# A change to a kernel

A Trainium2 kernel in raw Bass. Each change is traced through the code before it is run; then its result is given, and at the end why.

## The inputs

From the reference program:

~~~python
D_MODEL = 2048
BATCH = 1
SEQ = 256
DEPTH = 1
MIX_WIDTH = D_MODEL
ATT_WIDTH = MIX_WIDTH // 2
HGRN_WIDTH = MIX_WIDTH - ATT_WIDTH
HEAD_DIM = 128
N_ATT_HEADS = ATT_WIDTH // HEAD_DIM
N_KV_GROUPS = 2
HEADS_PER_GROUP = N_ATT_HEADS // N_KV_GROUPS
KV_WIDTH = N_KV_GROUPS * HEAD_DIM
CMP_BLOCK = 32
CMP_STRIDE = 16
SEL_BLOCK = 64
N_SEL = 16
WINDOW = 512
Q_BLOCK = 64
FORCE_BONUS = 1.0e4
ROPE_THETA = 10000.0
HGRN_HEAD_DIM = 128
N_HGRN_HEADS = HGRN_WIDTH // HGRN_HEAD_DIM
HGRN_CHUNK = 64
N_EXPERT_GROUPS = 4
EXPERTS_PER_GROUP = 8
N_EXPERTS = N_EXPERT_GROUPS * EXPERTS_PER_GROUP
EXPERT_TOP_K = 2
D_EXPERT = 512
IN_COLS = ATT_WIDTH + 6 * KV_WIDTH + 3 * N_ATT_HEADS + 4 * HGRN_WIDTH
EPS = 1e-6
kernel_name = 'hybrid_nsa_hgrn2_hmoe_block'
_drawn_inputs = setup_inputs
def setup_inputs(seed: int = 0) -> dict:
    key = jax.random.key(seed)
    ks = jax.random.split(key, 32)
    f32 = jnp.float32
    def nrm(k, shape, scale):
        return jax.random.normal(k, shape, f32) * scale
    L, D = DEPTH, D_MODEL
    offset = jax.random.randint(ks[2], (BATCH, 1), 0, 1024, dtype=jnp.int32)
    return {
        'x': nrm(ks[0], (BATCH, SEQ, D), 1.0),
        'c': nrm(ks[1], (BATCH, D), 1.0),
        'positions': offset + jnp.arange(SEQ, dtype=jnp.int32)[None, :],
        'w_ada': nrm(ks[3], (L, D, 6 * D), 0.5 * D ** -0.5),
        'b_ada': nrm(ks[4], (L, 6 * D), 0.02),
        'g_pre_mix': 1.0 + nrm(ks[5], (L, D), 0.05),
        'g_post_mix': 1.0 + nrm(ks[6], (L, D), 0.05),
        'g_pre_ffn': 1.0 + nrm(ks[7], (L, D), 0.05),
        'g_post_ffn': 1.0 + nrm(ks[8], (L, D), 0.05),
        'w_in': nrm(ks[9], (L, D, IN_COLS), D ** -0.5),
        'w_out': nrm(ks[10], (L, MIX_WIDTH, D), MIX_WIDTH ** -0.5),
        'cmp_pe_k': nrm(ks[11], (L, CMP_BLOCK, HEAD_DIM), 0.02),
        'cmp_w1_k': nrm(ks[12], (L, CMP_BLOCK * HEAD_DIM, HEAD_DIM), (CMP_BLOCK * HEAD_DIM) ** -0.5),
        'cmp_w2_k': nrm(ks[13], (L, HEAD_DIM, HEAD_DIM), HEAD_DIM ** -0.5),
        'cmp_pe_v': nrm(ks[14], (L, CMP_BLOCK, HEAD_DIM), 0.02),
        'cmp_w1_v': nrm(ks[15], (L, CMP_BLOCK * HEAD_DIM, HEAD_DIM), (CMP_BLOCK * HEAD_DIM) ** -0.5),
        'cmp_w2_v': nrm(ks[16], (L, HEAD_DIM, HEAD_DIM), HEAD_DIM ** -0.5),
        'hgrn_lb_logits': nrm(ks[17], (L + 1, HGRN_WIDTH), 0.5),
        'hgrn_g_norm': 1.0 + nrm(ks[18], (L, HGRN_WIDTH), 0.05),
        'w_group': nrm(ks[19], (L, D, N_EXPERT_GROUPS), D ** -0.5),
        'b_group': nrm(ks[20], (L, N_EXPERT_GROUPS), 0.01),
        'w_router': nrm(ks[21], (L, D, N_EXPERTS), D ** -0.5),
        'b_router': nrm(ks[22], (L, N_EXPERTS), 0.01),
        'w_gate': nrm(ks[23], (L, N_EXPERT_GROUPS, EXPERTS_PER_GROUP, D, D_EXPERT), D ** -0.5),
        'w_up': nrm(ks[24], (L, N_EXPERT_GROUPS, EXPERTS_PER_GROUP, D, D_EXPERT), D ** -0.5),
        'w_down': nrm(ks[25], (L, N_EXPERT_GROUPS, EXPERTS_PER_GROUP, D_EXPERT, D), D_EXPERT ** -0.5),
    }
def setup_inputs(seed=0):
    import zlib
    import numpy as np
    out = dict(_drawn_inputs(seed))
    spreads = {}
    factors = {'g_post_ffn': 3.885,
     'cmp_pe_k': 64.0,
     'cmp_pe_v': 8.0,
     'b_group': 3.158,
     'b_router': 6.414}
    for name, (base, spread) in spreads.items():
        noise = np.random.default_rng([zlib.crc32(name.encode()), seed]).standard_normal(out[name].shape)
        drawn = base * np.exp(spread * noise) if base else spread * noise
        out[name] = jnp.asarray(drawn.astype(out[name].dtype))
    for name, factor in factors.items():
        out[name] = (out[name] * factor).astype(out[name].dtype)
    return out
~~~

## The kernel

This version passes the check below. Parts that the changes do not touch are left out, as marked.

~~~python
from contextlib import ExitStack
import numpy as np
import concourse.bass as bass
from concourse import mybir
ALU = mybir.AluOpType
ACT = mybir.ActivationFunctionType
AX = mybir.AxisListType.X
F32 = mybir.dt.float32
I32 = mybir.dt.int32
U32 = mybir.dt.uint32
P = 128
D = 2048
S = 256
TT = S // P
# ... lines 15 to 20 left out
BLK = 512
# ... lines 22 to 34 left out
COL_V_SLC, COL_HQ, COL_HI = 1792, 2584, 4632
COL_GATES = 2560
N_GATES = 3 * NH
TQ, TKC, TVC, THQ, THF, TKS, TKW = 0, 8, 10, 12, 20, 28, 30
LEVELS = [128, 64, 32, 16, 8, 4, 2, 1]
ROPE_TILES = [(TKC, 5), (0, 1), (2, 2), (4, 3), (6, 4), (TKS, 7), (TKW, 9)]
REC_AFTER = {1: (0, 0), 2: (0, 4), 4: (1, 0), 5: (1, 4)}
OUT_BANKS = [(3, 4), (5, 6), (0, 1), (2, 7)]
# ... lines 43 to 52 stand in the diff
    [("first", q, 1) for q in range(4)] + ["w1k", ("HGb", 1), ("out", 1, 1), ("out", 3, 1)],
]
TRANSFERS = [[2 if name[0] == "head" else 1 for name in names] for names in SLOT_LOADS]
PLACE = {name: (slot, n) for slot, names in enumerate(SLOT_LOADS) for n, name in enumerate(names)}
HEAD_TILES = 14
HEAD_COL = 2840
C_ID, C_NEG, C_UP, C_LEV, C_CNEG, C_C01, C_IOTA, C_SUM, C_INVF = 0, 128, 256, 384, 576, 608, 640, 704, 864
C_TWO, C_COLS = 865, 901
# ... lines 61 to 73 left out
    for tt in range(TT):
# ... lines 75 to 116 left out
def block_kernel(nc, a, out):
    late_sums = nc.dram_tensor("late_sums", [4 * KT, P], F32, kind="Internal").ap()
    late_rows = nc.dram_tensor("late_rows", [4 * KT, P], F32, kind="Internal").ap()
    with ExitStack() as ctx:
# ... lines 121 to 132 left out
        def wait(eng, name, n=1):
            if name in STAGE_OF:
                name, n = STAGE_OF[name]
            eng.wait_ge(sig(name).sem, n)
# ... lines 137 to 143 left out
        RT = sb("RT", [P, 32, 256])
# ... lines 145 to 149 left out
        wide = sb("wide", [P, 2 * BLK])
        part = wide[:, 0:BLK]
# ... lines 152 to 171 left out
        silf = wide[:, BLK:2 * BLK]
# ... lines 173 to 182 left out
        w2 = RG[:, 1, 1024:1280].rearrange("p (v o) -> p v o", v=2)
        cmph = RG[:, 1, 1280:1600].rearrange("p (v o) -> p v o", v=2)
        vc4 = RG[:, 1, 1600:1856].rearrange("p (g o) -> p g o", g=KVG)
        kcT = RG[:, 1, 1856:1888].rearrange("p (g c) -> p g c", g=KVG)
        row_sum, row_bias, row_gain, row_one = (RG[:, 1, 1024 + P * n:1024 + P * (n + 1)] for n in range(4))
        gnorm = RG[:, 1, 0:1024]
        htok = RN[:, 1024:5120].rearrange("p (i t c) -> p i t c", i=4, t=TT)
        kT = RG[:, 0, :].rearrange("p (h t) -> p h t", h=NH)
# ... lines 191 to 198 stand in the diff
        squares = RT[:, THF:THF + NH, :].rearrange("p h t -> p (h t)")
        y = RH[:, :].rearrange("p (t d) -> p t d", t=TT)
        x_stage = RT[:, THF:THF + NH, :].rearrange("p h t -> p (h t)")
        y_square, x2_square = RN[:, 1024:1024 + BLK], RN[:, 3072:3072 + D]
        router_s = RN[:, 1536:2112].rearrange("p (k c) -> p k c", k=KT)
        router_a = RN[:, 2112:2752].rearrange("p (k c) -> p k c", k=KT)
        bias_sum, bias40, bias_diag = RN[:, 2752:2788], RN[:, 2800:2840], RN[0:36, 2848:2884]
        x2T = RT[:, 0:KT, :]
        h2T = x2T
        ysum = RT[:, KT:2 * KT, :].rearrange("p a b -> p (a b)").rearrange("p (t d) -> p t d", t=TT)
# ... lines 209 to 220 left out
        AHEAD = [blocks_of(RT[:, KT:2 * KT, :].rearrange("p a b -> p (a b)")), blocks_of(RH[:, :]),
                 blocks_of(RT[:, 0:KT, :].rearrange("p a b -> p (a b)"))]
# ... lines 223 to 225 left out
        bank = [ctx.enter_context(nc.psum_tensor(f"bank{i}", [P, BLK], F32)) for i in range(8)]
# ... lines 227 to 247 left out
        def _(sp):
# ... lines 249 to 253 left out
            ada, win, wout = a["w_ada"], a["w_in"], a["w_out"]
            ada_k = ada.rearrange("(k p) c -> p k c", p=P)
# ... lines 256 to 258 left out
            def head(q, r):
                s, n = PLACE[("head", q, r)]
                if n:
                    sp.wait_ge(sig(f"freed{s}").sem, n)
                for m in range(2):
                    sp.dma_start(rows_of(("head", q, r), 4, 2 * BLK)[:, :, m * BLK:(m + 1) * BLK],
# ... lines 265 to 267 left out
            def block_half(name, h):
                c0 = {"S0": 0, "S1": 512, "S2": 1024, "S3": 1536, "S4": 2048, "HIa": COL_HI, "HIb": COL_HI + 512,
                      "HGa": COL_HI + 1024, "HGb": COL_HI + 1536}[name]
                send((name, h), win_k[:, 8 * h:8 * h + 8, c0:c0 + BLK])
            def late(n):
                w, r = n // 4, n % 4
                send(("ada", n), ada_k[:, 4 * r:4 * r + 4, 2 * D + 1024 * w:2 * D + 1024 * (w + 1)])
            def out_half(n, h):
                send(("out", n, h), wout.rearrange("(k p) c -> p k c", p=P)[:, 8 * h:8 * h + 8, BLK * n:BLK * (n + 1)])
            head(0, 0)
            wait(sp, "small_loads_sent", 1)
            for q in range(4):
                for r in range(4):
                    if q or r:
                        head(q, r)
                for h in range(2):
                    first(q, h)
            send("hq", win_k[:, :, COL_HQ:COL_HQ + 2 * P])
            block_half("S0", 0)
# ... lines 287 to 348 stand in the diff
            def expert_halves(e):
                g, u, d = (w[bass.ds(e, 1)].rearrange("o p x -> p (o x)") for w in (wg, wu, wd))
# ... lines 351 to 357 stand in the diff
            wait(sp, "rows_sent", 16 * 8)
            wait(sp, "x_permuted1")
            ahead = [w.rearrange("p k c -> p (k c)") for w in AHEAD]
            sp.dma_start(ahead[0], expert_halves(1)[0]).then_inc(sig("ahead_landed0").sem, 16)
            wait(sp, "x2_ready", 8)
            sp.dma_start(ahead[1], expert_halves(1)[1]).then_inc(sig("ahead_landed1").sem, 16)
            wait(sp, "logits1")
            sp.dma_start(ahead[2], expert_halves(1)[2]).then_inc(sig("ahead_landed2").sem, 16)
# ... lines 366 to 394 left out
        def _(pe):
# ... lines 396 to 409 left out
            def first_mod(rs):
                for r in rs:
                    landed(pe, ("head", 0, r))
                    w = rows_of(("head", 0, r), 4, 2 * BLK)
# ... lines 414 to 417 left out
                    free(last, ("head", 0, r))
            def head_columns(q):
# ... lines 420 to 428 left out
                for j in range(8):
                    last = mm(bank[7][:, j:j + 1], wide[:, j * P:(j + 1) * P], ones[:, 0:1], start=True, stop=True)
                last.then_inc(sig("column_sums").sem, 1)
            def late_row(w, out):
                pe.wait_ge(sig("part_ready").sem, 4 + w + 1)
                for j in range(4):
                    last = mm(out[32 * j:32 * j + 32, :], ones[:, 0:32], late_sum[w][:, j * S:(j + 1) * S], start=True, stop=True,
                              skip_group_check=True)
                last.then_inc(sig("late_sums").sem, 1)
# ... lines 438 to 467 left out
            landed(pe, "hq")
            for k in range(KT):
                for m in range(2):
                    last = mm(bank[3][:, m * S:(m + 1) * S], rows_of("hq", KT, 2 * P)[:, k, m * P:(m + 1) * P], hT[:, k, :],
# ... lines 472 to 478 left out
            free(last, "hq")
# ... lines 480 to 503 left out
            def token_steps(name, ks):
                for k in ks:
# ... lines 506 to 508 left out
                    for tt in range(TT):
                        hk = hT[:, k, tt * P:(tt + 1) * P]
                        if name == "HIb" and 11 <= k < 15:
                            for h in range(4 * (k - 11), 4 * (k - 11) + 4)[2 * tt:2 * tt + 2]:
                                th = h // NH, h % NH
                                score = mm(bank[3][:, h * 16:(h + 1) * 16], RT[:, TQ + th[1], th[0] * P:(th[0] + 1) * P],
# ... lines 515 to 520 left out
            def level(n):
# ... lines 522 to 549 left out
                else:
                    for h in range(NH):
                        for tt in range(TT):
                            for q in range(4):
                                t0 = tt * P + q * 32
                                kk = kT[:, h, t0:t0 + 32] if s == 0 else zh[:, h, t0:t0 + 32]
                                qq = RT[:, THQ + h, t0:t0 + 32] if s == 0 else zh[:, h, t0:t0 + 32]
                                last = mm(bank[4 + n % 2][32 * q:32 * q + 32, (tt * NH + h) * 32:(tt * NH + h + 1) * 32],
                                          kk, qq, start=True, stop=True, skip_group_check=True)
                last.then_inc(sig("products").sem, 1)
            low, high = range(0, 8), range(8, 16)
            wait(pe, "head_taken", 6)
            feature_steps("S0", low)
            feature_steps("S0", high)
            level(0)
# ... lines 565 to 591 stand in the diff
            for v, name in enumerate(("w1k", "w1v")):
                landed(pe, name)
                wait(pe, "blocks_ready", v + 1)
                blkv = blocks[:, v * 1024:(v + 1) * 1024].rearrange("p (q c) -> p q c", q=CMP_LEN)
                for r in range(8):
                    for j in range(4):
                        q = 4 * r + j
                        last = mm(bank[3][32 * j:32 * j + 32, v * P:(v + 1) * P], blkv[:, q, :], rows_of(name, CMP_LEN, P)[:, q, :],
# ... lines 600 to 614 left out
            inc(last, "cmp_out")
            token_steps("HIb", range(7, 11))
            wait(pe, "roped", 5)
            wait(pe, "kc_ready")
            wait(pe, "vc_ready")
            token_steps("HIb", range(11, KT))
            wait(pe, "decay_ready")
# ... lines 622 to 628 stand in the diff
                    for jt in range(tt + 1):
                        aT = at[:, h, tt * P:(tt + 1) * P] if jt == 0 else at[:, h, S:S + P]
                        last = mm(o, aT, htok[:, h // 4, jt, (h % 4) * P:(h % 4 + 1) * P], start=jt == 0, stop=jt == tt)
            inc(last, "rec")
            def scores(h):
                g = h // 4
                for br, tk in enumerate((TKS, TKW)):
# ... lines 636 to 640 left out
                    for tt in range(TT):
                        c0, n = (0, P) if tt == 0 else (P, 2 * P)
                        last = mm(bank[b][:, c0:c0 + n], RT[:, TQ + h, tt * P:(tt + 1) * P], RT[:, tk + g, 0:n], start=True, stop=True)
# ... lines 644 to 665 left out
            def gate_steps(unit, ks):
# ... lines 667 to 669 left out
                for k in ks:
                    if k % 8 == 0:
                        landed(pe, (name, k // 8))
                    last = mm(bank[2][:, :], hT[:, k, tt * P:(tt + 1) * P], rows_of((name, k // 8), 8, BLK)[:, k % 8, :],
                              start=k == 0, stop=k == KT - 1)
                if tt == 1:
                    free(last, (name, ks[-1] // 8))
# ... lines 677 to 683 stand in the diff
            for g in range(KVG):
                for tt in range(TT):
                    last = tr(bank[1][:, (2 * g + tt) * P:(2 * g + tt + 1) * P], pcp[:, tt, g * P:(g + 1) * P], ident)
            inc(last, "pcT")
            wait(pe, "pcT_copied")
            for h in range(NH):
# ... lines 690 to 701 stand in the diff
            def mixed(k):
                return RT[:, TQ + k, :] if k < NH else RT[:, THQ + k - NH, :]
            def out_steps(n, h, tts=(0, 1)):
                landed(pe, ("out", n, h))
                for tt in tts:
                    for k in range(8 * h, 8 * h + 8):
                        if n == 0 and h == 0:
# ... lines 709 to 716 left out
            def x2_transposed(tt):
                for c in range(4):
# ... lines 719 to 725 left out
                    if tt == 1 and c == 2:
                        wait(pe, "y_copied", 7)
# ... lines 728 to 731 left out
            def logits(tt):
                if tt == 0:
                    wait(pe, "y_copied", 6)
# ... lines 735 to 740 left out
                        wait(pe, "x2T_dve", c - 1)
                    for k in range(4 * c, 4 * c + 4):
                        last = mm(bank[2][:, 64 * tt:64 * tt + 40], x2T[:, k, tt * P:(tt + 1) * P], router_a[:, k, :],
                                  start=k == 0, stop=k == KT - 1)
                inc(last, f"logits{tt}")
            wait(pe, "exps", 2 * NH)
            wait(pe, "probsT_copied1", NH)
# ... lines 748 to 756 stand in the diff
                    for j in range(2):
                        h = 2 * m + j
                        last = tr(bank[OUT_BANKS[2 + tt][m // 2]][:, (m % 2) * 256 + j * P:(m % 2) * 256 + (j + 1) * P],
                                  orec[:, tt, h * P:(h + 1) * P], ident)
# ... lines 761 to 774 stand in the diff
            wait(pe, "y_copied", 4)
# ... lines 776 to 788 stand in the diff
            last = mm(bank[3][:, 32:64], cst[:, C_UP:C_UP + P], sel[:, 1, :], start=False, stop=True)
            inc(last, "ranks")
            def gather_part(n, m):
                if m >= 3:
                    pe.wait_ge(sig("gathered_used").sem, (n - 1) * 4 + 1)
                elif not isinstance(n, int):
                    pe.wait_ge(sig("gathered_used").sem, (n - 1) * 4)
# ... lines 796 to 808 left out
            wait(pe, "y_copied", 8)
# ... lines 810 to 923 left out
        def _(act):
# ... lines 925 to 945 left out
            used(act, ("head", 0, 3))
            do(fn(wide[:, 0:BLK], bank[5][:, :], ACT.Copy), sig("shift_row"))
# ... lines 948 to 962 left out
            for b in range(4):
                do(fn(RT[:, THF + 2 * b:THF + 2 * b + 2, :], bank[3 + b][:, :], ACT.Sigmoid), sig("head_taken"))
            for b in range(3):
                do(fn(RT[:, THQ + 2 + 2 * b:THQ + 4 + 2 * b, :], bank[b][:, :], ACT.Silu), sig("head_taken"))
            fT = RT[:, THF:THF + NH, :]
            wait(act, "forget_ready")
            do(fn(fT, fT, ACT.Ln), sig("forget_log"))
            used(act, "hq")
            do(fn(RT[:, THQ:THQ + 2, :], bank[3][:, :], ACT.Silu), sig("hq_taken"))
            wait(act, "gates_sum")
            do(fn(gts[:, :, :], bank[7][:, 256:320].rearrange("p (t c) -> p t c", t=TT)[:, :, 0:N_GATES], ACT.Sigmoid), sig("gates_ready"))
            def send_row(w, src):
                wait(act, "late_sums", w + 1)
                do(fn(late_sum[w][:, 0:S], src, ACT.Copy), sig("rows_taken"))
                settle()
                if w:
                    wait(act, "rows_sent", 16 * w)
                act.dma_start(late_sums[8 * w:8 * w + 8, :].rearrange("(j a) p -> j (a p)", j=4), late_sum[w][0:P:32, 0:S])\
                    .then_inc(sig("rows_sent").sem, 16)
            def decay(n):
                wait(act, "spans", n + 1)
                do(fn(z, z, ACT.Exp), sig("decays"))
            def take(name, half_, dst):
                if half_ == 0:
                    used(act, (name, 1))
                do(fn(dst, bank[PAIR[name][half_]][:, :], ACT.Copy), sig("block_taken"))
            decay(0)
# ... lines 990 to 995 stand in the diff
            decay(3)
# ... lines 997 to 1011 stand in the diff
                wait(act, "products_used", 8 + n % 2)
                if n >= 2:
                    wait(act, "roped_mul", n - 1)
                for half_, other in ((slice(0, 64), slice(64, P)), (slice(64, P), slice(0, 64))):
                    do(fn(bank[5 - n % 2][half_, :].rearrange("p (a t) -> p a t", a=2), RT[other, c0:c0 + 2, :], ACT.Copy),
                       sig("turned") if half_.start else None)
            for n in range(5):
                turn(n)
            take("HIa", 0, htok[:, 0, 0, :])
            take("HIa", 1, htok[:, 0, 1, :])
# ... lines 1022 to 1040 left out
                        c0, n = (0, P) if tt == 0 else (P, 2 * P)
                        s0 = 24 + 12 * (h % 2) + 2 * br + tt
                        do(fn(probs[:, h % 2, br, c0:c0 + n], bank[b][:, c0:c0 + n], ACT.Exp, bias=st[:, s0:s0 + 1],
                              scale=SCALE, accum_out=st[:, s0 + 4:s0 + 5]), sig("exps") if tt else None)
            def gate_taken(unit):
                name, tt = ("HGa", "HGb")[unit // 2], unit % 2
                if tt == 0:
                    wait(act, "gate_full", unit // 2 + 1)
# ... lines 1049 to 1062 stand in the diff
                    do(fn(RT[:, TQ + h - 1, :], bank[0][:, 0:S], ACT.Copy), sig("oT_copied"))
                wait(act, "probsT0", h + 1)
                do(fn(probsT[:, h % 2, 0, :], bank[1][:, 0:384], ACT.Copy), sig("probsT_copied0"))
                if h in REC_AFTER:
                    t, h0 = REC_AFTER[h]
                    wait(act, f"rec_taken{t}", 2)
                    for j in range(h0, h0 + 4):
                        n = t * NH + j
                        do(fn(squares[:, n * P:(n + 1) * P], orec[:, t, j * P:(j + 1) * P], ACT.Square, accum_out=st[:, n:n + 1]),
                           sig("rec_squares") if n == 15 else None)
            wait(act, "oT", NH)
            do(fn(RT[:, TQ + NH - 1, :], bank[0][:, 0:S], ACT.Copy), sig("oT_copied"))
            settle()
# ... lines 1076 to 1082 stand in the diff
                      bank[OUT_BANKS[2 + tt][0]][:, :].rearrange("p (h t) -> p h t", h=4), ACT.Copy), sig("recT_copied"))
            for tt in range(TT):
                wait(act, f"x_again{tt}", 16)
                do(fn(by_rows(x_t[:, tt, :]), in_rows(x_stage), ACT.Copy), sig(f"x_permuted{tt}"))
            do(fn(st[:, 43:44], ones[:, 0:1], ACT.Sqrt))
            def y_squares(n, tt):
                if tt == 0:
                    wait(act, "y_half", n + 1)
                else:
                    used(act, ("out", n, 1))
                do(fn(y_square, bank[OUT_BANKS[n][tt]][:, :], ACT.Square, accum_out=st[:, 20 + 4 * tt + n:21 + 4 * tt + n]), sig("y_squares"))
                settle()
            def second_norm(tt):
                wait(act, f"y_var{tt}")
                do(fn(st[:, 2 + tt:3 + tt], st[:, 2 + tt:3 + tt], ACT.Sqrt), sig(f"y_sd{tt}"))
            def x2T_copies(tt, cs):
                for c in cs:
                    wait(act, "x2_T", 4 * tt + c + 1)
                    do(fn(x2T[:, 4 * c:4 * c + 4, tt * P:(tt + 1) * P],
                          bank[([5, 6, 0, 5, 6, 0, 1, 5])[4 * tt + c]][:, :].rearrange("p (k t) -> p k t", k=4), ACT.Copy), sig("x2T_act"))
            def x2_squares(tt):
                wait(act, "x2_ready", 4 * tt + 4)
# ... lines 1105 to 1121 stand in the diff
            x2T_copies(1, range(2))
            x2_squares(1)
            wait(act, "group_shift")
            for tt in range(TT):
                do(fn(rt[:, 208 + 4 * tt:212 + 4 * tt], lg[tt][:, 0:NGRP], ACT.Exp, bias=rt[:, 216 + tt:217 + tt],
                      accum_out=rt[:, 218 + tt:219 + tt]))
            do(fn(rt[:, 220:222], rt[:, 220:222], ACT.Exp), sig("route_exp"))
            act.sem_inc(sig("rows_copied").sem, 1)
# ... lines 1130 to 1164 left out
        def _(pool):
# ... lines 1166 to 1187 left out
            wait(pool, "rows_sent", 16 * 2)
# ... lines 1189 to 1211 left out
            wait(pool, "rows_sent", 16 * 6)
# ... lines 1213 to 1225 left out
            wait(pool, "rows_sent", 16 * 8)
# ... lines 1227 to 1242 left out
        def _(dve):
# ... lines 1244 to 1252 left out
            def head_quarter(q, r):
                if r == 0 and q > 0:
                    wait(dve, "column_sums", q)
                landed(dve, ("head", q, r))
                w = rows_of(("head", q, r), 4, 2 * BLK)
                for k in range(4):
                    c = silv[:, 4 * r + k:4 * r + k + 1]
                    if r == 0 and k == 0:
                        ins = ts(wide[:, :], w[:, k, :], c, None, ALU.mult)
                    else:
                        ins = stt(wide[:, :], w[:, k, :], c, wide[:, :], ALU.mult, ALU.add)
                    if k < 3:
                        step(ins)
                    else:
                        free(ins, ("head", q, r))
                        used(dve, ("head", q, r))
                if r == 3:
                    dve.sem_inc(sig("part_ready").sem, 1)
            def wide_quarter(n):
                w_, r = n // 4, n % 4
                acc_w = late_sum[w_]
                if r == 0 and w_ == 0:
                    wait(dve, "column_sums", 4)
                if r == 0 and w_ >= 2:
                    wait(dve, "rows_sent", 16 * (w_ - 1))
                landed(dve, ("ada", n))
                w = rows_of(("ada", n), 4, 2 * BLK)
                for k in range(4):
                    c = silv[:, 4 * r + k:4 * r + k + 1]
                    if r == 0 and k == 0:
                        ins = ts(acc_w, w[:, k, :], c, None, ALU.mult)
                    else:
                        ins = stt(acc_w, w[:, k, :], c, acc_w, ALU.mult, ALU.add)
                    if k < 3:
                        step(ins)
                    else:
                        free(ins, ("ada", n))
                        used(dve, ("ada", n))
                if r == 3:
                    dve.sem_inc(sig("part_ready").sem, 1)
# ... lines 1293 to 1312 left out
            used(dve, ("head", 0, 3))
            do(v.tensor_copy(wide[:, BLK:2 * BLK], bank[6][:, :]), sig("part_ready"))
# ... lines 1315 to 1350 left out
            fT = RT[:, THF:THF + NH, :]
# ... lines 1352 to 1357 left out
            wide_quarter(0)
# ... lines 1359 to 1365 left out
            qflat = RT[:, THQ:THQ + NH, :].rearrange("p h t -> p (h t)")
# ... lines 1367 to 1405 left out
                    c0 = C_LEV + 32 * (n - 3)
                    mask = cst[:, c0:c0 + 32].rearrange("p (o i) -> p o i", o=1).broadcast_to([P, 16, 32])
                    src = bank[4 + n % 2][:, :].rearrange("p (m i) -> p m i", m=16)
                    dst = (acc if n == 3 else acc_new).rearrange("p (m i) -> p m i", m=16)
                    step(tt_op(dst, src, mask, ALU.mult), "products_used")
                    if n > 3:
                        step(tt_op(acc, acc, acc_new, ALU.add))
            spans(0)
# ... lines 1414 to 1426 stand in the diff
                    c0 = tt * S + 32 * q
                    do(v.tensor_copy(at[32 * q:32 * q + 32, :, c0:c0 + 32],
                                     acc[32 * q:32 * q + 32, tt * 256:(tt + 1) * 256].rearrange("p (h i) -> p h i", h=NH)),
                       sig("decay_ready") if tt and q == 3 else None)
            wait(dve, "trig")
            sin2, cos2 = (w[:, :].rearrange("p (o t) -> p o t", o=1).broadcast_to([P, 2, S]) for w in (sinT, cosT))
            def rope(n):
                c0, taken = ROPE_TILES[n]
# ... lines 1435 to 1438 left out
                step(tt_op(RT[:, c0:c0 + 2, :], RT[:, c0:c0 + 2, :], cos2, ALU.mult))
                step(tt_op(RT[:, c0:c0 + 2, :], RT[:, c0:c0 + 2, :], tmp, ALU.add), "roped")
            rope(0)
            wait(dve, "block_taken", 6)
            wait(dve, "rows_sent", 16 * 2)
            for w, (src, pe0) in enumerate(((TKC, V_PEK), (TVC, V_PEV))):
                dst = blocks[:, w * 1024:(w + 1) * 1024].rearrange("p (q g c) -> p q g c", q=CMP_LEN, g=KVG)
                step(v.memset(dst[:, :, :, NC_CMP:16], 0.0))
                for g in range(KVG):
                    strided = RT[:, src + g, :].rearrange("p (c q) -> p q c", q=CMP_STRIDE)
                    for hf in range(2):
                        pos = vec[:, 1, pe0 + 16 * hf:pe0 + 16 * hf + 16].rearrange("p (q o) -> p q o", o=1)\
                            .broadcast_to([P, CMP_STRIDE, NC_CMP])
# ... lines 1452 to 1470 stand in the diff
            def per_block(c0):
                return cst[:, c0:c0 + 32].rearrange("p (t o c) -> p t o c", t=TT, o=1).broadcast_to([P, TT, NH, 16])
            def bcast(col):
                return st[:, col:col + 16].rearrange("p (n o) -> p n o", o=1).broadcast_to([P, 16, 16])
            step(tt_op(cs, bank[3][:, 0:256].rearrange("p (t h c) -> p t h c", t=TT, h=NH), per_block(C_CNEG), ALU.add), "cmp_masked")
            step(v.reduce_max(st[:, 48:64], cs2, AX))
            step(tt_op(cs2, cs2, bcast(48), ALU.subtract), "pc_shifted")
            wait(dve, "pc_exp")
            step(tt_op(cs, cs, per_block(C_C01), ALU.mult))
            step(v.reduce_sum(st[:, 48:64], cs2, AX))
            step(ts(st[:, 48:64], st[:, 48:64], 1e-30, None, ALU.max))
            step(v.reciprocal(st[:, 48:64], st[:, 48:64]))
            wait(dve, "gates_ready")
            step(tt_op(st[:, 48:64].rearrange("p (t h) -> p t h", t=TT), st[:, 48:64].rearrange("p (t h) -> p t h", t=TT),
# ... lines 1485 to 1491 stand in the diff
            def maxima(h):
                s0 = 24 + 12 * (h % 2)
                future = cst[:, C_NEG:C_NEG + P].rearrange("p (o j) -> p o j", o=1).broadcast_to([P, 2, P])
                for br in range(2):
                    wait(dve, "scores", 2 * h + br + 1)
                    diagonal = bank[3 + 2 * (h % 2) + br][:, 0:3 * P].rearrange("p (c j) -> p c j", c=3)[:, 0:3:2, :]
                    do(tt_op(diagonal, diagonal, future, ALU.add))
                settle()
# ... lines 1500 to 1509 left out
            for h in range(NH):
# ... lines 1511 to 1513 left out
                step(tt_op(st[:, s0 + 8:s0 + 12].rearrange("p (b t) -> p b t", b=2), st[:, s0 + 8:s0 + 12].rearrange("p (b t) -> p b t", b=2),
                           gts[:, :, 3 * h + 1:3 * h + 3].rearrange("p t b -> p b t"), ALU.mult))
                for br in range(2):
                    for tt in range(TT):
                        c0, n = (0, P) if tt == 0 else (P, 2 * P)
                        w = probs[:, h % 2, br, c0:c0 + n]
                        do(ts(w, w, st[:, s0 + 8 + 2 * br + tt:s0 + 9 + 2 * br + tt], None, ALU.mult), sig("probs") if tt else None)
                if h + 1 < NH:
# ... lines 1522 to 1528 stand in the diff
            wait(dve, "g_silu")
            for tt in range(TT):
                g_t = htok[:, 2:4, tt, :]
                do(tt_op(g_t, g_t, gnorm.rearrange("p (i c) -> p i c", i=2), ALU.mult))
            wait(dve, "rec_sd")
            step(v.reciprocal(st[:, 0:16], st[:, 0:16]))
            for tt in range(TT):
                for h in range(NH):
# ... lines 1537 to 1550 stand in the diff
                do(tt_op(by_rows(y[:, tt, :])[:, :, q].rearrange("p b q -> p q b"),
                         bank[OUT_BANKS[n][tt]][:, :].rearrange("p (q b) -> p q b", b=KB),
                         RG[:, 0, n * BLK:(n + 1) * BLK].rearrange("p (q b) -> p q b", b=KB), ALU.mult), sig("y_copied"))
# ... lines 1554 to 1565 stand in the diff
            def over_columns(w, n):
                return w.rearrange("p (k o) -> p k o", o=1).broadcast_to([P, KT, n])
            do(tt_op(router_s, wrt[:, :, 0:36], over_columns(aff[:, 3, :], 36), ALU.mult))
            step(v.memset(router_a, 0.0))
            do(tt_op(router_a[:, :, 0:NGRP], wrt[:, :, 0:NGRP], over_columns(aff[:, 2, :], NGRP), ALU.mult))
            do(tt_op(router_a[:, :, 8:40], wrt[:, :, NGRP:36], over_columns(aff[:, 2, :], NE), ALU.mult))
            do(ts(bias_diag, ident[0:36, 0:36], brt[:, 0:1], None, ALU.mult))
            step(v.reduce_sum(bias_sum, router_s.rearrange("p k c -> p c k"), AX), "router_folded")
            def first_norm(tt):
                wait(dve, "y_squares", 6 + 2 * tt)
# ... lines 1576 to 1794 left out
~~~

## The check

Each version is built for the chip and then run in the instruction-level simulator with its race detector on. The run must end, and the outputs must be finite and agree with the reference within bounds. A version can fail by a data race, a semaphore race, a deadlock, NaN or inf, wrong values, a read of memory that it has not written, or a refusal by the build. The simulator fills memory that was never written with NaN and refuses most reads of bytes that still belong to an earlier tile. The race detector takes semaphore waits and drains, with what follows from them, as order. Queue order serves between TensorE's matmuls and transposes, except in the row-tile case below; on another engine it does not order a compute instruction's write after an earlier compute instruction's read, whatever the distance. It also counts as data races, when nothing orders them, two engines on one PSUM bank and 32-partition quadrant, reads included; two matmuls from different row tiles of one tiling mode into one bank and quadrant; and two Pool instructions in which different Q7 cores both read or both write the same 16 partitions, the cores being counted from each operand's start partition. A wait on an engine's compute instruction covers its earlier compute instructions. Most reads of SBUF or PSUM bytes last written under another tensor's name are refused, padding included.

## Change 1, to the kernel above

~~~diff
--- before.py
+++ after.py
@@ -43,10 +43,10 @@
 PAIR = {"S0": (0, 1), "S1": (2, 7), "S2": (0, 1), "S3": (2, 7), "S4": (0, 1), "HIa": (2, 7), "HIb": (0, 1)}
 HALVES = [(name, h) for name in ("S0", "S1", "S2", "S3", "S4", "HIa", "HIb", "HGa") for h in range(2)]
 SLOT_LOADS = [
-    [("head", q, 0) for q in range(4)] + ["hq"] + [("ada", n) for n in range(1, 8, 2)] + ["w1v"]
-    + [("ada", n) for n in range(11, 32, 2)],
-    [("head", q, 1) for q in range(4)] + [("ada", n) for n in range(0, 9, 2)] + [("ada", 9)]
-    + [("ada", n) for n in range(10, 32, 2)],
+    [("head", q, 0) for q in range(4)] + ["hq"] + [("ada", n) for n in range(1, 12, 2)] + ["w1v"]
+    + [("ada", n) for n in range(15, 32, 2)],
+    [("head", q, 1) for q in range(4)] + [("ada", n) for n in range(0, 13, 2)] + [("ada", 13)]
+    + [("ada", n) for n in range(14, 32, 2)],
     [("head", q, 2) for q in range(4)] + HALVES[0::2] + [("out", 0, 0), ("out", 2, 0)],
     [("head", q, 3) for q in range(4)] + HALVES[1::2] + [("out", 1, 0), ("out", 2, 1)],
     [("first", q, 0) for q in range(4)] + [("HGb", 0), ("out", 0, 1), ("out", 3, 0)],
@@ -191,8 +191,8 @@
         slot4, z = (ring[:, s, :, :].rearrange("p a b -> p (a b)") for s in (4, 5))
         at = RX[:, 0:3072].rearrange("p (h c) -> p h c", h=NH)
         acc, acc_new, blocks = slot4[:, 0:512], slot4[:, 512:1024], slot4[:, 1024:3072]
-        late_sum = [wide[:, :], slot4[:, 1024:2048], wide[:, :], RT[:, TKC:TKC + 4, :].rearrange("p h t -> p (h t)")] \
-            + 2 * [wide[:, :], RT[:, TKS:TKS + 4, :].rearrange("p h t -> p (h t)")]
+        late_sum = [wide[:, :], slot4[:, 1024:2048], wide[:, :], RT[:, THF:THF + 4, :].rearrange("p h t -> p (h t)")] \
+            + 2 * [wide[:, :], RT[:, TKC:TKC + 4, :].rearrange("p h t -> p (h t)")]
         cpart, cmps = slot4[:, 3072:3328], slot4[:, 3328:3584]
         z = z[:, 0:2048]
         orec = RG[:, 0, :].rearrange("p (t c) -> p t c", t=TT)
@@ -287,62 +287,64 @@
             late(0)
             block_half("S0", 1)
             late(1)
+            late(2)
             block_half("S1", 0)
-            late(2)
+            late(3)
             block_half("S1", 1)
-            late(3)
+            late(4)
             block_half("S2", 0)
-            late(4)
+            late(5)
             block_half("S2", 1)
-            late(5)
+            late(6)
             block_half("S3", 0)
-            late(6)
+            late(7)
             block_half("S3", 1)
-            late(7)
+            late(8)
             block_half("S4", 0)
-            late(8)
+            late(9)
             block_half("S4", 1)
+            late(10)
+            block_half("HIa", 0)
+            late(11)
+            late(12)
             send("w1v", w1(a["cmp_w1_v"]))
-            block_half("HIa", 0)
-            late(9)
             wait(sp, "products", 8)
             send("w1k", w1(a["cmp_w1_k"]))
             block_half("HIa", 1)
-            late(10)
+            late(13)
             block_half("HIb", 0)
+            late(14)
             block_half("HIb", 1)
-            late(11)
-            late(12)
+            late(15)
+            late(16)
             block_half("HGa", 0)
+            late(17)
             block_half("HGa", 1)
-            late(13)
+            late(18)
             wait(sp, "pc_ready")
             block_half("HGb", 0)
             block_half("HGb", 1)
-            late(14)
-            late(15)
+            late(19)
+            late(20)
+            late(21)
             out_half(0, 0)
-            late(16)
+            late(22)
             out_half(1, 0)
-            for n in range(17, 20):
-                late(n)
-            out_half(0, 1)
-            late(20)
-            out_half(1, 1)
-            late(21)
-            late(22)
-            out_half(2, 0)
             late(23)
             late(24)
-            out_half(2, 1)
             late(25)
+            out_half(0, 1)
             late(26)
-            out_half(3, 0)
+            out_half(1, 1)
             late(27)
             late(28)
+            late(29)
+            out_half(2, 0)
+            late(30)
+            out_half(2, 1)
+            late(31)
+            out_half(3, 0)
             out_half(3, 1)
-            for n in range(29, 32):
-                late(n)
             wg = a["w_gate"].rearrange("e (p k) c -> e p (k c)", p=P)
             wu = a["w_up"].rearrange("e (p k) c -> e p (k c)", p=P)
             wd = a["w_down"].rearrange("e (p k) c -> e p (k c)", p=P)
@@ -351,7 +353,7 @@
                 return [g[:, 0:4096], u[:, 0:4096], g[:, 4096:8192], u[:, 4096:8192], d[:, 0:4096], d[:, 4096:8192]]
             def dst_of(s):
                 return ring[:, s, :, :].rearrange("p a b -> p (a b)")
-            for s in (2, 3, 1, 0, 4, 5):
+            for s in (1, 0, 2, 4, 3, 5):
                 wait(sp, f"freed{s}", len(SLOT_LOADS[s]))
                 sp.dma_start(dst_of(s), expert_halves(0)[s]).then_inc(sig(f"expert_landed{s}").sem, 16)
             used(sp, ("out", 3, 1))
@@ -565,27 +567,29 @@
             wait(pe, "head_taken", 7)
             wait(pe, "gates_ready")
             feature_steps("S1", low)
+            late_row(0, bank[6][:, 0:S])
             level(1)
             feature_steps("S1", high)
             level(2)
             wait(pe, "block_taken", 2)
             feature_steps("S2", low)
-            late_row(0, bank[6][:, 0:S])
             level(3)
             feature_steps("S2", high)
             level(4)
             wait(pe, "block_taken", 4)
             key_value_steps("S3", low)
+            wait(pe, "rows_taken", 1)
+            late_row(1, bank[6][:, 0:S])
             level(5)
             key_value_steps("S3", high)
             level(6)
             wait(pe, "block_taken", 6)
             key_value_steps("S4", low)
-            wait(pe, "rows_taken", 1)
-            late_row(1, bank[6][:, 0:S])
             level(7)
             key_value_steps("S4", high)
             level(8)
+            wait(pe, "rows_taken", 2)
+            late_row(2, bank[6][:, 0:S])
             wait(pe, "block_taken", 8)
             token_steps("HIa", range(0, KT))
             wait(pe, "products_used", 3)
@@ -622,7 +626,7 @@
             wait(pe, "cmp_masked")
             wait(pe, "roped_mul", 7)
             wait(pe, "block_taken", 14)
-            wait(pe, "rows_taken", 2)
+            wait(pe, "rows_taken", 3)
             for tt in range(TT):
                 for h in range(NH):
                     o = bank[3 + 2 * tt + h // 4][:, (h % 4) * P:(h % 4 + 1) * P]
@@ -677,7 +681,7 @@
                 elif ks[-1] == KT - 1:
                     last.then_inc(sig("gate_full").sem, 1)
             gate_steps(0, low)
-            late_row(2, bank[0][:, S:2 * S])
+            late_row(3, bank[0][:, S:2 * S])
             wait(pe, "roped", 7)
             scores(0)
             wait(pe, "pc_ready")
@@ -690,12 +694,12 @@
                 if h + 1 < NH:
                     scores(h + 1)
                 if h > 0:
-                    if h == 5:
+                    if h in (3, 7):
                         wait(pe, "oT_copied", h - 1)
-                        late_row(3, bank[0][:, S:2 * S])
+                        late_row(4 + h // 4, bank[0][:, S:2 * S])
                     gate_steps(h // 2, low if h % 2 == 0 else high)
-                    if h in (1, 5):
-                        wait(pe, "rows_taken", 3 + h // 5)
+                    if h in (1, 3, 7):
+                        wait(pe, "rows_taken", {1: 4, 3: 5, 7: 6}[h])
                     values(h - 1)
                 probs_T(h)
             values(NH - 1)
@@ -748,9 +752,7 @@
             out_steps(0, 0)
             wait(pe, "probsT_copied0", NH)
             wait(pe, "gate_taken", 4)
-            late_row(4, bank[7][:, 0:S])
             out_steps(1, 0)
-            wait(pe, "rows_taken", 5)
             for tt in range(TT):
                 for m in range(4):
                     wait(pe, "rec_gated", tt * NH + 4 * (m // 2) + 4)
@@ -761,14 +763,14 @@
                     last.then_inc(sig("recT").sem, 1)
             wait(pe, "recT_copied", 4)
             out_steps(0, 1)
+            late_row(6, bank[7][:, 0:S])
             out_steps(1, 1)
             out_steps(2, 0)
-            late_row(5, bank[7][:, 0:S])
+            wait(pe, "rows_taken", 7)
+            late_row(7, bank[7][:, 0:S])
             out_steps(3, 0, (0,))
-            wait(pe, "rows_taken", 6)
+            wait(pe, "rows_taken", 8)
             out_steps(3, 0, (1,))
-            wait(pe, "y_copied", 2)
-            late_row(6, bank[3][:, 0:S])
             out_steps(2, 1, (0,))
             out_steps(3, 1, (0,))
             out_steps(2, 1, (1,))
@@ -776,13 +778,12 @@
             wait(pe, "router_folded")
             mm(bank[6][:, 0:36], ones[:, :], bias_sum, start=True, stop=False)
             inc(mm(bank[6][:, 0:36], ones[0:36, :], bias_diag, start=False, stop=True), "router_bias")
-            late_row(7, bank[4][:, 0:S])
             x2_transposed(0)
             logits(0)
             out_steps(3, 1, (1,))
             x2_transposed(1)
             logits(1)
-            wait(pe, "rows_taken", 8)
+            wait(pe, "y_copied", 2)
             wait(pe, "chosen")
             mm(bank[3][:, 0:32], cst[:, C_UP:C_UP + P], sel[:, 0, :], start=True, stop=True)
             mm(bank[3][:, 32:64], ones[:, :], sel[:, 0, :], start=True, stop=False)
@@ -990,6 +991,7 @@
             take("S0", 0, RT[:, TQ:TQ + 2, :])
             take("S0", 1, RT[:, TQ + 2:TQ + 4, :])
             decay(1)
+            send_row(0, bank[6][:, 0:S])
             decay(2)
             take("S1", 0, RT[:, TQ + 4:TQ + 6, :])
             take("S1", 1, RT[:, TQ + 6:TQ + 8, :])
@@ -997,15 +999,15 @@
             decay(4)
             take("S2", 0, RT[:, TKC:TKC + 2, :])
             take("S2", 1, RT[:, TVC:TVC + 2, :])
-            send_row(0, bank[6][:, 0:S])
             decay(5)
+            send_row(1, bank[6][:, 0:S])
             decay(6)
             take("S3", 0, RT[:, TKS:TKS + 2, :])
             take("S3", 1, vtok[:, 0, :, :])
             decay(7)
             take("S4", 0, RT[:, TKW:TKW + 2, :])
-            send_row(1, bank[6][:, 0:S])
             take("S4", 1, vtok[:, 1, :, :])
+            send_row(2, bank[6][:, 0:S])
             def turn(n):
                 c0, taken = ROPE_TILES[n]
                 wait(act, "block_taken", taken)
@@ -1049,14 +1051,14 @@
                 else:
                     used(act, (name, 1))
                 do(fn(htok[:, 2 + unit // 2, tt, :], bank[2][:, :], ACT.Copy), sig("gate_taken"))
-            send_row(2, bank[0][:, S:2 * S])
+            send_row(3, bank[0][:, S:2 * S])
             exps(0)
             for h in range(NH):
                 if h + 1 < NH:
                     exps(h + 1)
                 if h > 0:
-                    if h == 5:
-                        send_row(3, bank[0][:, S:2 * S])
+                    if h in (3, 7):
+                        send_row(4 + h // 4, bank[0][:, S:2 * S])
                     if h % 2 == 1:
                         gate_taken(h // 2)
                     wait(act, "oT", h)
@@ -1076,7 +1078,6 @@
             wait(act, "rec_var")
             do(fn(st[:, 0:16], st[:, 0:16], ACT.Sqrt), sig("rec_sd"))
             do(fn(htok[:, 2:4, :, :], htok[:, 2:4, :, :], ACT.Silu), sig("g_silu"))
-            send_row(4, bank[7][:, 0:S])
             for tt in range(TT):
                 wait(act, "recT", 4 * tt + 2)
                 do(fn(RT[:, THQ:THQ + 4, tt * P:(tt + 1) * P],
@@ -1105,17 +1106,18 @@
                 do(fn(x2_square, x_t[:, tt, :], ACT.Square, accum_out=st[:, 4 + tt:5 + tt]), sig(f"x2_squares{tt}"))
                 wait(act, f"x2_var{tt}")
                 do(fn(st[:, 4 + tt:5 + tt], st[:, 4 + tt:5 + tt], ACT.Sqrt), sig(f"x2_sd{tt}"))
-            for n in range(2):
-                for tt in range(TT):
-                    y_squares(n, tt)
-            send_row(5, bank[7][:, 0:S])
-            send_row(6, bank[3][:, 0:S])
+            y_squares(0, 0)
+            y_squares(0, 1)
+            send_row(6, bank[7][:, 0:S])
+            y_squares(1, 0)
+            y_squares(1, 1)
+            send_row(7, bank[7][:, 0:S])
             y_squares(2, 0)
             y_squares(3, 0)
             second_norm(0)
             x2_squares(0)
             y_squares(2, 1)
-            send_row(7, bank[4][:, 0:S])
+            wait(act, "rows_sent", 16 * 8)
             x2T_copies(0, range(4))
             y_squares(3, 1)
             second_norm(1)
@@ -1414,13 +1416,17 @@
             wide_quarter(1)
             wait(dve, "hq_taken")
             factors(0)
+            wide_quarter(2)
+            wide_quarter(3)
             products(0)
             used(dve, ("first", 3, 0))
             for n in range(1, 8):
                 spans(n)
-                wide_quarter(n + 1)
+                wide_quarter(n + 3)
                 factors(n)
                 products(n)
+            wide_quarter(11)
+            wide_quarter(12)
             products(8)
             for tt in range(TT):
                 for q in range(4):
@@ -1452,19 +1458,20 @@
                         do(tt_op(dst[:, 16 * hf:16 * hf + 16, g, 0:NC_CMP], strided[:, :, hf:hf + NC_CMP], pos, ALU.add),
                            sig("blocks_ready") if g == 1 and hf == 1 else None)
             settle()
-            wide_quarter(9)
+            wide_quarter(13)
             for n in range(1, 4):
                 rope(n)
-            wide_quarter(10)
+            wide_quarter(14)
             used(dve, "w1v")
             do(v.tensor_copy(cpart, bank[3][:, 0:2 * P]), sig("cmp_part"))
             rope(4)
             rope(5)
-            wide_quarter(11)
+            wide_quarter(15)
             wait(dve, "cmp_out")
             do(v.tensor_copy(kcT[:, :, :], bank[3][:, 448:480].rearrange("p (g c) -> p g c", g=KVG)), sig("kc_ready"))
             do(v.tensor_copy(vc4[:, :, :], bank[3][:, 0:2 * P].rearrange("p (g c) -> p g c", g=KVG)), sig("vc_ready"))
             rope(6)
+            wide_quarter(16)
             wait(dve, "cmp_scores")
             cs = cmps.rearrange("p (t h c) -> p t h c", t=TT, h=NH)
             cs2 = cmps.rearrange("p (n c) -> p n c", c=16)
@@ -1485,7 +1492,7 @@
                        gts[:, :, :].rearrange("p t (h b) -> p t h b", b=3)[:, :, :, 0], ALU.mult))
             step(v.memset(pcp[:, :, :], 0.0))
             step(tt_op(pcp[:, :, :].rearrange("p t (h c) -> p (t h) c", c=32)[:, :, 0:16], cs2, bcast(48), ALU.mult), "pc_ready")
-            wide_quarter(12)
+            wide_quarter(17)
             wait(dve, "rec")
             for tt in range(TT):
                 do(v.tensor_copy(orec[:, tt, BLK:2 * BLK], bank[4 + 2 * tt][:, :]), sig(f"rec_taken{tt}"))
@@ -1522,7 +1529,7 @@
                     maxima(h + 1)
                 wait(dve, "probsT1", h + 1)
                 do(v.tensor_copy(probsT[:, h % 2, 1, :], bank[7][:, 0:384]), sig("probsT_copied1"))
-                wide_quarter(13 + h)
+                wide_quarter(18 + h)
             wait(dve, "rec_squares")
             step(ts(st[:, 0:16], st[:, 0:16], 1.0 / HD, EPS, ALU.mult, ALU.add), "rec_var")
             wait(dve, "g_norm_in", 16)
@@ -1537,14 +1544,14 @@
                     n = tt * NH + h
                     o = orec[:, tt, h * P:(h + 1) * P]
                     do(stt(o, o, st[:, n:n + 1], htok[:, 2 + h // 4, tt, (h % 4) * P:(h % 4 + 1) * P], ALU.mult, ALU.mult), sig("rec_gated"))
-            wide_quarter(21)
-            wide_quarter(22)
+            wide_quarter(26)
+            wide_quarter(27)
             for tt in range(TT):
                 wait(dve, "recT", 4 * tt + 4)
                 do(v.tensor_copy(RT[:, THQ + 4:THQ + 8, tt * P:(tt + 1) * P],
                                  bank[OUT_BANKS[2 + tt][1]][:, :].rearrange("p (h t) -> p h t", h=4)), sig("recT_copied"))
-            for n in range(23, 28):
-                wide_quarter(n)
+            wide_quarter(28)
+            wide_quarter(29)
             def gain_y(n, tt):
                 wait(dve, "y_squares", 2 * n + tt + 1 if n < 2 else 3 + n + 2 * tt)
                 q = slice(32 * n, 32 * n + 32)
@@ -1554,12 +1561,10 @@
             wait(dve, "gains_in", 16)
             gain_y(0, 0)
             gain_y(0, 1)
-            wide_quarter(28)
-            wide_quarter(29)
+            wide_quarter(30)
+            wide_quarter(31)
             gain_y(1, 0)
             gain_y(1, 1)
-            wide_quarter(30)
-            wide_quarter(31)
             wait(dve, "aff2_in", 32)
             wait(dve, "router_in", 32)
             wait(dve, "brt_in", 32)
~~~

### Trace

1. The hunks in the diff's order.
- `SLOT_LOADS`: slot 0 takes ada 1..11 odd, w1v, then 15..31 odd. Slot 1 takes ada 0..12 even, 13, then 14..30 even.
- `late_sum`: entry 3 moves from `RT[TKC:TKC+4]` to `RT[THF:THF+4]`. Entries 5 and 7 move from TKS to TKC. Even entries stay in `wide`.
- SP: ada quarters are sent earlier; expert slots are waited for in the order 1, 0, 2, 4, 3, 5.
- PE, early: `late_row(0..2)` come earlier, all into bank 6; `rows_taken` becomes 3 before `rec`.
- PE, attention: row 3 goes to bank 0 after `gate_steps(0, low)`; rows 4 and 5 at h = 3 and 7, with `rows_taken` 4, 5, 6.
- PE, output: rows 6 and 7 go to bank 7; `y_copied` 2 moves.
- ACT: `send_row` calls follow, plus a `rows_sent` 128 wait before `x2T_copies`.
- DVE: `wide_quarter` calls are advanced.

2. Slot order. SP sends ada 0..12, w1v, 13, 14, and so on. Slot 0 sees 1, 3, ..., 11, w1v, 15, ... and slot 1 sees 0, 2, ..., 12, 13, 14, 16, .... Both match the lists in `SLOT_LOADS`, so the counts in `PLACE` agree.

3. Early deadlock? DVE runs quarters 2 and 3 before `products(0)`. `late(3)` follows `block_half("S1", 0)`, whose slot 2 needs S0 low freed; PE does that before `level(0)`. At n = 1, quarter 4 follows S1 half 1, which needs S0 high, also before `level(0)`. At n = 4, quarter 7 follows S3 half 0, which needs S2 low, before `level(3)`. At n = 7, quarter 10 follows S4 half 1, which needs S3 high, before `level(6)`. Quarters 11 and 12 follow HIa half 0, which needs S4 low, before `level(7)`, and they stand ahead of the SP wait on `products` 8. No cycle shows.

4. Row waits, early. Quarter 8 (w = 2) waits for `rows_sent` 16 at n = 5. Row 0 needs quarter 3 and is sent by ACT after `decay(1)`, so it comes in time. Quarter 12 (w = 3) waits for 32. Row 1 needs quarter 7, is multiplied before `level(5)` and is sent after `decay(5)`. Row 2 needs quarter 11, which comes before `products(8)`; `late_row(2)` follows `level(8)`. These close. In bank 6, row 1 waits for `rows_taken` 1, row 2 for 2, and `rec` for 3.

5. Does row 1's sum in `slot4[:, 1024:2048]` clash with `blocks`? DVE does `wait(dve, "rows_sent", 16 * 2)` before writing blocks, and row 1 is the second row sent. Closed.

6. Attention loop. Row 4 needs quarter 19, made at DVE h = 1, and PE wants it at h = 3. Row 5 needs quarter 23, made at h = 5, and PE wants it at h = 7. Quarter 20 at h = 2 waits for `rows_sent` 64, row 3. Quarter 24 at h = 6 waits for 80, row 4, sent by ACT at h = 3. No cycle. Bank 0 is guarded by `oT_copied` h-1 before each row and by `rows_taken` 5 and 6 before `values`.

7. The new home of row 3. `late_sum[3]` is `RT[:, THF:THF + 4, :]`, tiles 20..23. DVE writes it in quarters 12..15. PE reads it in `late_row(3)`. ACT then runs `fn(late_sum[w][:, 0:S], src, ACT.Copy)`, settles, and starts the DMA from `late_sum[w][0:P:32, 0:S]`: tile 20, partitions 0, 32, 64, 96, columns 0..255. Its completion takes `rows_sent` from 48 to 64. `squares = RT[:, THF:THF + NH, :]` occupies the same tiles. Is the DMA's read finished before `squares` is written?

8. ACT by hand. `send_row(3)` waits for `late_sums` 4, copies, settles, waits for `rows_sent` 48 (rows 0..2 only) and issues the DMA. Then come `exps(0)` and the loop. At h = 0: `exps(1)`, `probsT0` 1, the copy. At h = 1: `exps(2)`, `gate_taken(0)`, `oT` 1, the copy, `probsT0` 2, the copy. `REC_AFTER[1]` is (0, 0), so after `wait(act, f"rec_taken{t}", 2)` with t = 0 it writes `squares[:, n*P:(n+1)*P]` for n = 0..3. For n = 0 and 1 that is tile 20, columns 0..127 and 128..255, over all partitions. Those are exactly the bytes the DMA reads on four partitions.

9. Does a wait on another engine carry `rows_sent` 64 to ACT first? On DVE, `wide_quarter` waits only at r = 0: quarter 16 for 48, and quarter 20 for 64. Quarter 20 is `wide_quarter(18 + h)` at h = 2. What ACT needs from DVE by its h = 1 squares is nothing later than `maxima(2)`, issued in DVE's h = 1 iteration before quarter 19; `probs` for h = 0 via PE's `values(0)`, and `rec_taken0`, issued just after quarter 17, come earlier. All precede quarter 20. PE's `rows_taken` 4 at h = 1 marks ACT's copy, not the DMA. Pool's `rows_sent` 96 and 128, and SP's 128, need rows not yet sent. ACT's own next wait for 64 is inside `send_row(4)` at h = 3.

10. Can the queue or `settle()` supply the order? `settle()` stands before `dma_start` in `send_row` and precedes the transfer. The Trainium skill's DMA page says a DMA's data is known to be complete only once its full semaphore increment has arrived; issuing from ACT's queue only starts it. The body of `exps` is partly left out, but its printed inputs are `scores` and the DVE maxima, and neither carries row 3's completion. The old entry 3 lay in tiles 8..11, apart from `squares`, so `squares` needed no such wait.

11. Other places, briefly. Entry 5 in TKC (tiles 8..11) is first written at h = 2, after the compression blocks used those tiles. Entry 7 waits for `rows_sent` 96. `x2T` covers tiles 0..15, and ACT's added `wait(act, "rows_sent", 16 * 8)` guards it. Bank 7 for row 6 follows `recT_copied` 4; row 7 waits for `rows_taken` 7, and out 3 on tt = 1 for 8. These close. Quarter 12 overwrites the forget logs in THF after `spans(7)` and `factors(7)`; the bodies of `spans` and `factors` are left out, so the last read cannot be fixed from the printed lines.

12. Weighing. The semaphore counts and slot sequences hold together, so a hang is unlikely. The fault is the unordered pair in steps 7 to 9: row 3's outgoing DMA reads tile 20 while ACT's first `squares` may write it. It exists on every schedule as a missing order, whether or not the transfer usually ends early, and the race detector goes by waits. The forecast is a data race in SBUF, in the attention loop at h = 1.

Verdict before the run: it fails with a data race (chance of passing: 6 in 100).

### Result

The version failed with a data race.

~~~text
RaceCondition: Single-core race (core 0)
WRITE(RT) without proper synchronization with prior op READ(RT) that updates rows_sent to 64, but this WRITE only waited on rows_sent >= 48. The prior op is SDMA packets on HWDGE queue of Activation (qActDynamicHW) engines 0,1,2,3 (#9 on engine 0).
Prior Instruction I-3342 : ACT DMACopy wait:S[rows_sent]>=48 out=[dt.float32@late_sums_set+3072:[[256, 4], [1, 256]]] in=[dt.float32@RT_set+5120:[[262144, 4], [1, 256]]] queue=qActDynamicHW mode=Copy oob_is_err=True cce_op=AluOpType.bypass single_packet=False ant_dge_precooked=False  update:S[rows_sent]+=16
Current Instruction I-3372 : ACT Activation wait:S[rec_taken0]>=2 out=[dt.float32@RT_set+5120:[[8192, 128], [1, 128]], dt.float32@st_set:[[64, 128], [1, 1]]] in=[dt.float32@RG_set:[[4096, 128], [1, 128]], 0, 1, 0] func=ActivationFunctionType.Square  update:S[act_steps]++1
~~~

## Trying a fix

Step 8 found this fault. The READ(RT), I-3342, is row 3's outgoing DMA, which lifts `rows_sent` from 48 to 64. The WRITE, I-3372, is the first `squares` activation at +5120, tile 20, behind only `rec_taken0` 2. ACT must wait for 64 before it, at h = 1.

~~~diff
--- before.py
+++ after.py
@@ -1066,4 +1066,6 @@
                 wait(act, "probsT0", h + 1)
                 do(fn(probsT[:, h % 2, 0, :], bank[1][:, 0:384], ACT.Copy), sig("probsT_copied0"))
+                if h == 1:
+                    wait(act, "rows_sent", 16 * 4)
                 if h in REC_AFTER:
                     t, h0 = REC_AFTER[h]
~~~

The wait covers the full completion of row 3's DMA before any `squares` write, and the later blocks of `squares` follow it on ACT. It cannot close a cycle, since that DMA was issued before `exps(0)`, and row 4's increments come only from ACT after it. The remaining risk is a second race hidden behind the first, in the output phase, where rows 6 and 7 and several waits moved; their printed orders look closed. Chance of passing: 80 in 100.

The patched version passed the check.

The run confirms that the added wait closes the reported race and that no second fault hid behind it in the check; the patched version was not run on a chip. The patch cures the fault. It gives up the overlap of row 3's DMA with ACT's h = 1 `squares`, and keeps the whole change. The printed lines show no other place to mend. The earlier `late_row` calls and the bank 7 moves passed together, none tested alone.

## Why change 1 failed

The rule that decides the case comes from the race detector's reading of waits and from the Trainium skill's DMA page: once a DMA's full semaphore increment has arrived, its read of its source is over for certain, and issue from an engine's queue orders no later compute write of that engine after that read.

Before the change, ACT's next printed write on row 3's tiles was `x2T_copies`, behind the `rows_sent` 112 wait of `send_row(7)`. A chip has the same missing order.

The trace in hindsight. Steps 7 to 9 decided it and hold.

Step 10 had to pass over the left-out part of `exps`; the reported wait of 48 settles that nothing there carried 64. Step 11 left open whether quarter 12 overwrites the forget logs before their last read, because `spans` and `factors` are left out. The patched version keeps that placement and passes, so the checker finds no fault there. The same pass supports the closings of steps 2 to 6 and 11 in the simulator.

To carry over. When a change moves a buffer that an outgoing DMA reads, list every other name for the new bytes and check that the next compute write is ordered after that DMA's full completion count, by its own engine's wait or through another engine that waited, even when it runs on the engine that issued the DMA. A later DMA's write is also ordered after the read where its packet follows the reading packet in the same ring, but not across the DMA engines.
